# A change to a kernel

A Trainium2 kernel in raw Bass. Each change is traced through the code before it is run; then its result is given, and at the end why.

## The inputs

From the reference program:

~~~python
D_MODEL = 1024
BATCH = 1
SEQ = 1024
DEPTH = 1
D_MIX = D_MODEL
RWKV_HEAD = 64
RWKV_HEADS = 8
RWKV_WIDTH = RWKV_HEADS * RWKV_HEAD
DECAY_LORA = 64
ICLR_LORA = 64
GATE_LORA = 128
MLA_HEADS = 8
MLA_NOPE = 64
MLA_ROPE = 32
MLA_V = 64
MLA_WIDTH = MLA_HEADS * MLA_V
Q_LORA = 384
KV_LORA = 256
ROPE_BASE = 10000.0
ATTN_BLOCK = 128
D_FF = 4 * D_MODEL
ALPHA = (2 * DEPTH) ** 0.25
BETA = (8 * DEPTH) ** -0.25
LN_EPS = 1e-5
RMS_EPS = 1e-6
GN_EPS = 64e-5
RWKV_SPLITS = [RWKV_WIDTH, RWKV_WIDTH, RWKV_WIDTH, DECAY_LORA, ICLR_LORA, GATE_LORA]
MLA_SPLITS = [Q_LORA, KV_LORA, MLA_ROPE]
RWKV_COLS = sum(RWKV_SPLITS)
MLA_COLS = sum(MLA_SPLITS)
IN_COLS = RWKV_COLS + MLA_COLS
kernel_name = "hymba_rwkv7_mla_deepnorm_layer"
_drawn_inputs = setup_inputs
def setup_inputs(seed: int = 0) -> dict:
    key = jax.random.key(seed)
    ks = jax.random.split(key, 26)
    f32 = jnp.float32
    nrm = lambda k, shape, s: jax.random.normal(k, shape, f32) * s
    L = DEPTH
    x = jax.random.normal(ks[0], (BATCH, SEQ, D_MODEL), f32)
    offset = jax.random.randint(ks[1], (BATCH, 1), 0, 4096, dtype=jnp.int32)
    positions = (offset + jnp.arange(SEQ, dtype=jnp.int32)[None, :]).astype(jnp.int32)
    return {
        "x": x,
        "positions": positions,
        "w_in": nrm(ks[2], (L, D_MODEL, IN_COLS), D_MODEL ** -0.5),
        "shift_mu": jax.random.uniform(ks[3], (L, RWKV_COLS), f32),
        "decay_w0": jax.random.uniform(ks[4], (L, RWKV_WIDTH), f32, -5.0, 1.0),
        "decay_w2": nrm(ks[5], (L, DECAY_LORA, RWKV_WIDTH), 0.1),
        "iclr_a0": nrm(ks[6], (L, RWKV_WIDTH), 0.5),
        "iclr_a2": nrm(ks[7], (L, ICLR_LORA, RWKV_WIDTH), 0.1),
        "gate_g2": nrm(ks[8], (L, GATE_LORA, RWKV_WIDTH), GATE_LORA ** -0.5),
        "k_k": 0.85 + nrm(ks[9], (L, RWKV_WIDTH), 0.05),
        "k_a": 1.0 + nrm(ks[10], (L, RWKV_WIDTH), 0.05),
        "r_k": nrm(ks[11], (L, RWKV_HEADS, RWKV_HEAD), 0.1),
        "lnx_g": 1.0 + nrm(ks[12], (L, RWKV_WIDTH), 0.1),
        "lnx_b": nrm(ks[13], (L, RWKV_WIDTH), 0.01),
        "q_norm_g": 1.0 + nrm(ks[14], (L, Q_LORA), 0.1),
        "w_uq": nrm(ks[15], (L, Q_LORA, MLA_HEADS * (MLA_NOPE + MLA_ROPE)), Q_LORA ** -0.5),
        "kv_norm_g": 1.0 + nrm(ks[16], (L, KV_LORA), 0.1),
        "w_ukv": nrm(ks[17], (L, KV_LORA, MLA_HEADS * (MLA_NOPE + MLA_V)), KV_LORA ** -0.5),
        "w_out": nrm(ks[18], (L, D_MIX, D_MODEL), BETA * D_MIX ** -0.5),
        "ln1_g": 1.0 + nrm(ks[19], (L, D_MODEL), 0.1),
        "ln1_b": nrm(ks[20], (L, D_MODEL), 0.01),
        "w_ffn1": nrm(ks[21], (L, D_MODEL, D_FF), D_MODEL ** -0.5),
        "w_ffn2": nrm(ks[22], (L, D_FF, D_MODEL), BETA * D_FF ** -0.5),
        "ln2_g": 1.0 + nrm(ks[23], (L, D_MODEL), 0.1),
        "ln2_b": nrm(ks[24], (L, D_MODEL), 0.01),
    }
def setup_inputs(seed=0):
    import zlib
    import numpy as np
    out = dict(_drawn_inputs(seed))
    spreads = {}
    factors = {'decay_w2': 5.632,
     'k_k': 61.592,
     'k_a': 17.667,
     'lnx_g': 8.275,
     'lnx_b': 64.0,
     'q_norm_g': 8.0,
     'kv_norm_g': 7.917,
     'ln1_b': 5.671,
     'ln2_b': 5.711}
    for name, (base, spread) in spreads.items():
        noise = np.random.default_rng([zlib.crc32(name.encode()), seed]).standard_normal(out[name].shape)
        drawn = base * np.exp(spread * noise) if base else spread * noise
        out[name] = __import__('jax').numpy.asarray(drawn.astype(out[name].dtype))
    for name, factor in factors.items():
        out[name] = (out[name] * factor).astype(out[name].dtype)
    return out
~~~

## The kernel

This version passes the check below. Parts that the changes do not touch are left out, as marked.

~~~python
from contextlib import ExitStack
import numpy as np
import concourse.bass as bass
from concourse import mybir
ALU = mybir.AluOpType
ACT = mybir.ActivationFunctionType
F32 = mybir.dt.float32
F32R = mybir.dt.float32r
I32 = mybir.dt.int32
AX_X = mybir.AxisListType.X
P = 128
D = 1024
S = 1024
KT = D // P
TT = S // P
HALF = 512
# ... lines 17 to 20 left out
RT = RW // P
# ... lines 22 to 28 left out
CH = 64
NC_ = S // CH
EXP_M05 = float(np.exp(-0.5))
SCALE = float((HD + ROPE) ** -0.5)
# ... lines 33 to 36 left out
C_KK = C_A0 + RT
# ... lines 38 to 50 left out
class Steps:
    def __init__(self, sem):
        self.sem, self.base, self.n = sem, 0, 0
    def on(self, eng):
        self.eng, self.base, self.n = eng, self.base + self.n, 0
        return self
    def mark(self, ins):
        ins.then_inc(self.sem, 1)
        self.n += 1
        return self.n
    def wait(self, n=None):
        self.eng.wait_ge(self.sem, self.base + (self.n if n is None else n))
# ... lines 63 to 71 left out
    def at(self, name, kb, shape, dtype=F32):
        return self.nc.alloc_sbuf_tensor_at(name, shape, dtype, offset=BASE + int(kb * KB))
def sems(nc, ctx, *names):
    return [ctx.enter_context(nc.semaphore(n)) for n in names]
# ... lines 76 to 96 left out
        last = nc.tensor.matmul(out[:, c, tt, :], square[:, tt * P:(tt + 1) * P], ones_block[:, 0:P:HD],
                                start=True, stop=True)
    return last
def project_in(nc, mem, k, x, w_in, positions):
# ... lines 101 to 127 left out
    with ExitStack() as ctx:
        consts_in, cols_in, xT_ready, xhi_done, xlo_done, keep_done = sems(
# ... lines 130 to 143 left out
        def _(sp):
# ... lines 145 to 153 left out
            sp.dma_start(pos[:], positions.to_broadcast([P, S])).then_inc(pos_in, 16)
# ... lines 155 to 206 left out
        def _(act):
# ... lines 208 to 212 left out
            act.wait_ge(keep_done, 1)
            def pair(i, trip):
                for j in range(2):
                    act.wait_ge(slab_mm[j], trip + 1)
                    nc.scalar.activation(hT[:, 2 * i + j, :], ps[:, 2 * j:2 * j + 2, :].rearrange("p b n -> p (b n)"),
                                         ACT.Identity, scale=keep[:, bass.ds(2 * i + j, 1)]).then_inc(h_scaled[j], 1)
# ... lines 219 to 233 left out
            for n, (_, _, _, width) in enumerate(LATENTS):
                act.wait_ge(sum_mm, n + 1)
                act.wait_ge(init, 2)
                nc.scalar.activation(root[n][:], ps[:, 4 + 2 * n:6 + 2 * n, :].rearrange("p b n -> p (b n)"), ACT.Sqrt,
                                     scale=1.0 / width, bias=rms_eps[:]).then_inc(rooted, 1)
# ... lines 239 to 243 left out
            for c in range(RT):
                nc.scalar.activation(key_square[c][:], hT[:, T_K + c, :], ACT.Square,
                                     scale=cols[:, C_KK + c:C_KK + c + 1]).then_inc(keys_squared, 1)
# ... lines 247 to 252 left out
        def _(dve):
# ... lines 254 to 259 left out
            def mix(j, i, trip):
                dve.wait_ge(h_scaled[j], trip + 1)
                flat = ps[:, 2 * j:2 * j + 2, :].rearrange("p b n -> p (b n)")
                nc.vector.scalar_tensor_tensor(hT[:, 2 * i + j, 1:S], flat[:, 0:S - 1],
                                               cols[:, bass.ds(C_MU + 2 * i + j, 1)], hT[:, 2 * i + j, 1:S],
                                               ALU.mult, ALU.add).then_inc(h_mixed[j], 1)
# ... lines 266 to 269 left out
            def angles():
# ... lines 271 to 274 left out
                step.wait()
                step.mark(V.tensor_scalar(a, a, col(C_FREQ), None, ALU.mult))
                step.wait()
                step.mark(V.tensor_scalar(u, a, 1.0 / PI2, MAGIC, ALU.mult, ALU.add))
                step.wait()
                step.mark(V.tensor_scalar(u, u, MAGIC, None, ALU.subtract))
                for c in (C1, C2, C3):
                    step.wait()
                    step.mark(V.scalar_tensor_tensor(a, u, -c, a, ALU.mult, ALU.add))
                step.wait()
                step.mark(V.tensor_scalar(a, a, PI_BELOW, -PI_BELOW, ALU.min, ALU.max))
                step.wait()
                step.mark(V.scalar_tensor_tensor(turns[pe32, :], trig[pe32, :], -1.0, trig[pe32, :], ALU.mult, ALU.max))
                step.wait()
                V.tensor_scalar(trig[pe32, :], turns[pe32, :], -1.0, float(np.pi / 2), ALU.mult, ALU.add)\
                    .then_inc(sin_in, 1)
            def add_squares():
                for j in range(2):
                    dve.wait_ge(h_mixed[j], early)
                for n, (_, tiles, _, _) in enumerate(LATENTS):
                    dve.wait_ge(squared, n + 1)
                    for c in range(1, tiles):
                        if c > 1:
                            step.wait()
# ... lines 299 to 302 left out
            def rotate_key():
# ... lines 304 to 306 left out
                step.wait()
                step.mark(V.tensor_tensor(key_rot[pe32, :], hT[pe32, T_PE, :], trig[pe32, :], ALU.mult))
                step.mark(V.tensor_tensor(turns[pe32, :], hT[sw32, T_PE, :], trig[sw32, :], ALU.mult))
                step.wait()
                V.tensor_tensor(key_rot[pe32, :], key_rot[pe32, :], turns[pe32, :], ALU.add).then_inc(rotated, 1)
# ... lines 312 to 327 left out
            nc.vector.tensor_scalar(keep[:], cols[:, C_MU:C_MU + SLABS], -1.0, 1.0, ALU.mult, ALU.add)\
                .then_inc(keep_done, 1)
# ... lines 330 to 332 left out
            for a, b, extra in ((0, 1, angles), (1, 2, rotate_key), (2, 4, lambda: invert(0)),
                                (4, 5, lambda: (step.wait(), normalise(0), invert(1))),
                                (5, 6, lambda: (step.wait(), normalise(1)))):
# ... lines 336 to 340 left out
            step.wait()
# ... lines 342 to 344 left out
def mla(nc, mem, k, t):
    hT, cols, ident, ps = k.hT, k.cols, k.ident, k.ps
    ym_hi, ym_lo = k.ym_hi, k.ym_lo
# ... lines 348 to 369 left out
    T = ((2, 3), (4, 5))
# ... lines 371 to 376 stand in the diff
    TAKES += [(qt, (0, 1) if qt >= TT // 2 else ((TT - 1 - qt) % 2,)) for qt in S_ORDER] + [("m", (0, 1))]
# ... lines 378 to 382 left out
        return sum(b in banks for _, banks in TAKES[:names.index(what)])
# ... lines 384 to 390 stand in the diff
            "b_m_ready")
# ... lines 392 to 399 left out
        def _(sp):
            def load(h, p):
                sp.dma_start(w_uq[p][:], t["w_uq"][h]).then_inc(w_in[p], 16)
                sp.dma_start(w_ukv[p][:], t["w_ukv"][h]).then_inc(w_in[p], 16)
# ... lines 404 to 409 stand in the diff
                    load(2 * i + p, p)
        @block.tensor
        def _(pe):
# ... lines 413 to 425 left out
            def k_item(h, p):
                pe.wait_ge(q_pe_done, h + 1)
# ... lines 428 to 442 left out
            def s_item(h, p, qt):
# ... lines 444 to 446 left out
                for n, b in enumerate(BANKS[qt]):
                    take(h, qt, b)
                    keys = slice(n * HALF, min((n + 1) * HALF, (qt + 1) * P))
# ... lines 450 to 464 left out
            def st(h, p, kt):
# ... lines 466 to 470 left out
                for b in range(2):
# ... lines 472 to 476 left out
                    keys = slice(kt * P, (kt + 1) * P)
# ... lines 478 to 533 left out
        def _(act):
            def front(h, p, n):
                if n == 0:
                    for b in range(2):
                        act.wait_ge(item[b], USES[b] * h + nth("q", b) + 1)
                    nc.scalar.activation(q_hi[p][lo64, :], flat(A, lo64), ACT.Copy).then_inc(q_hi_done, 1)
                    if not (type(h) is int and h == 0):
                        act.wait_ge(q_ready, h)
                    nc.scalar.activation(q_pe[hi64, :], flat(A, hi64), ACT.Copy).then_inc(q_pe_done, 1)
                if n == 1:
                    for b in range(2):
                        act.wait_ge(item[b], USES[b] * h + nth("k", b) + 1)
                    nc.scalar.activation(k_hi[p][lo64, :], flat(A, lo64), ACT.Copy).then_inc(k_hi_done, 1)
# ... lines 547 to 553 left out
            def sweep(h, p, more):
                for kt in range(TT):
                    act.wait_ge(st_ready, TT * h + kt + 1)
                    act.wait_ge(pv_done, TT * h + kt - 2 + PROBS_FREE)
                    nc.scalar.activation(probs[kt % 3][:, kt * P:S], flat(T[kt % 2])[:, kt * P:S], ACT.Exp,
                                         scale=SCALE).then_inc(exp_done, 1)
# ... lines 560 to 569 left out
                nc.scalar.activation(att[:], flat(O), ACT.Copy).then_inc(o_read, 1)
# ... lines 571 to 577 left out
            sweep(NH - 1, 1, False)
        @block.vector
# ... lines 580 to 585 stand in the diff
            for p in range(2):
                last = V.tensor_tensor(k_lo[p][pe32, :], k.key_rot[pe32, :], k_hi[p][pe32, :].bitcast(F32), ALU.subtract)
# ... lines 588 to 596 left out
            def front_q(h, p, first=False):
                dve.wait_ge(q_hi_done, h + 1)
                low_part(q_lo[p], q_hi[p])
                dve.wait_ge(q_pe_done, h + 1)
# ... lines 601 to 609 left out
            def maxima(h, p):
                for qt in S_ORDER:
                    for n, b in enumerate(BANKS[qt]):
# ... lines 613 to 618 left out
                step.wait()
# ... lines 620 to 627 left out
            def leave(h, p):
                step.wait()
# ... lines 630 to 633 left out
            step.wait()
# ... lines 635 to 654 left out
        def _(pool):
            step = k.pool_steps.on(pool)
            G = nc.gpsimd
            def rotate(h, p):
                pool.wait_ge(rot_ready, 2 * h + 2)
                step.mark(G.tensor_tensor(q_hi[p][pe32, :], rot_a[pe32, :], rot_b[pe32, :], ALU.add))
                step.mark(G.tensor_tensor(rot_a[pe32, :], rot_a[pe32, :], rot_b[pe32, :], ALU.add))
                step.wait()
                G.tensor_tensor(q_lo[p][pe32, :], rot_a[pe32, :], q_hi[p][pe32, :].bitcast(F32), ALU.subtract)\
                    .then_inc(q_ready, 1)
            def store(h, p, i):
                rows = slice(64 * p, 64 * p + 64)
                pool.wait_ge(y_ready, h + 1 + ATT_FREE)
                step.mark(G.tensor_tensor(ym_hi[rows, i, :], y_full[rows, :], ones[rows, 0:1].to_broadcast([64, S]),
                                          ALU.mult))
                step.wait()
                G.tensor_tensor(ym_lo[rows, i, :], y_full[rows, :], ym_hi[rows, i, :].bitcast(F32), ALU.subtract)\
# ... lines 672 to 680 left out
            step.wait()
# ... lines 682 to 687 left out
            with pool.Fori(0, NH // 2 - 1) as i:
                step.enter(i, 6)
                for p in range(2):
# ... lines 691 to 696 stand in the diff
    step.mark(V.reciprocal(k.att_recip[0:HD, :], k.att[rows, :]))
    step.wait()
    step.mark(V.tensor_tensor(k.att_y[rows, :], k.att[0:HD, :], k.att_recip[0:HD, :], ALU.mult))
    step.wait()
    step.mark(V.tensor_copy(k.ym_hi[rows, tile, :], k.att_y[rows, :]))
    step.wait()
    step.mark(V.tensor_tensor(k.ym_lo[rows, tile, :], k.att_y[rows, :], k.ym_hi[rows, tile, :].bitcast(F32), ALU.subtract))
def widened(stats, wide, c):
    src = stats[:, c, :, :].rearrange("p t h -> p (t h)").rearrange("p (a o) -> p a o", o=1)
    return wide[:].rearrange("p (a d) -> p a d", d=HD), src.to_broadcast([P, 2 * TT, HD])
def spread_stats(nc, outs, wide, ident):
    for tt in range(TT):
        at = tt % 4 * P
        last = nc.tensor.matmul(outs[tt // 4][:, at:at + P], wide[:, tt * P:(tt + 1) * P], ident[:], start=True, stop=True)
    return last
SB = 16
def matrices(x):
    return x.rearrange("(c m p r j) -> c m p r j", c=RT, m=NC_, p=2, j=CH)[:, :, :, 0:CH, :]
def rwkv_inputs(nc, mem, k, t):
# ... lines 716 to 718 left out
    logw = [mem.at(f"logw{j}", 102 + 4 * j, [P, S]) for j in range(2)]
    rate = [mem.at(f"rate{j}", 110 + 4 * j, [P, S]) for j in range(RT)]
# ... lines 721 to 734 stand in the diff
    spare = mem.at("spare", 4.75, [P, 1])
    k.own_merge = mem.at("own_merge", 153, [P, 12, CH], I32)
    k.eye = mem.at("eye", 156, [P, CH])
    beta, cum, kk = k.beta, k.cum, k.kk
    flat = lambda b: ps[:, b:b + 2, :].rearrange("p b n -> p (b n)")
    SPREAD = (6, 4)
    with ExitStack() as ctx:
# ... lines 742 to 767 stand in the diff
            sp.dma_start(k.gate[:], t["gate_g2"]).then_inc(later_in, 16)
            sp.dma_start(k.chunk_mask[:], t["chunk_mask"]).then_inc(later_in, 16)
            for p in range(2):
# ... lines 771 to 803 stand in the diff
        def _(pe):
            def lora(c):
                for n, (done, free) in enumerate(((z_mm, logw_done), (a_mm, rate_done))):
# ... lines 807 to 811 left out
                    last.then_inc(done, 1)
# ... lines 813 to 822 stand in the diff
            pe.wait_ge(tanh_done, 1)
            lora(0)
# ... lines 825 to 839 stand in the diff
            for c in range(RT):
                act.wait_ge(z_mm, c + 1)
                if c >= 2:
                    act.wait_ge(cum_done, c - 1)
                nc.scalar.activation(logw[c % 2][:], flat(0), ACT.Sigmoid, bias=cols[:, C_W0 + c:C_W0 + c + 1])\
                    .then_inc(logw_done, 1)
                act.wait_ge(a_mm, c + 1)
                nc.scalar.activation(beta[:, c, :], flat(2), ACT.Sigmoid, bias=cols[:, C_A0 + c:C_A0 + c + 1])\
                    .then_inc(rate_done, 1)
                act.wait_ge(rate_done, c + 1)
                act.wait_ge(keep_done, 1)
                nc.scalar.activation(rate[c][:], beta[:, c, :], ACT.Identity, scale=cols[:, C_KA + c:C_KA + c + 1],
                                     bias=keep_a[:, c:c + 1]).then_inc(key_rate, 1)
# ... lines 853 to 870 stand in the diff
            V.tensor_scalar(keep_a[:], cols[:, C_KA:C_KA + RT], -1.0, 1.0, ALU.mult, ALU.add).then_inc(keep_done, 1)
            out, src = widened(norm, wide[0], 0)
            V.tensor_copy(out, src).then_inc(wide_done, 1)
# ... lines 874 to 881 stand in the diff
                dve.wait_ge(key_rate, c + 1)
                dve.wait_ge(spread, c + 1)
                V.scalar_tensor_tensor(kk[:, c, :], hT[:, T_K + c, :], cols[:, C_KK + c:C_KK + c + 1],
                                       flat(SPREAD[c % 2]), ALU.mult, ALU.mult).then_inc(kk_done, 1)
                dve.wait_ge(kk_done, c + 1)
                V.scalar_tensor_tensor(beta[:, c, :], beta[:, c, :], -1.0, kk[:, c, :], ALU.mult, ALU.mult)\
                    .then_inc(beta_done, 1)
            def decay_keys(c):
# ... lines 890 to 896 stand in the diff
                dve.wait_ge(later_in, 96)
# ... lines 898 to 910 stand in the diff
            decay_sum(2)
# ... lines 912 to 929 stand in the diff
                pool.wait_ge(key_rate, c + 1)
                pool.wait_ge(kk_done, c + 1)
                nc.gpsimd.tensor_tensor(hT[:, T_K + c, :], hT[:, T_K + c, :], rate[c][:], ALU.mult)\
                    .then_inc(blend_done, 1)
            def widen(c):
                pool.wait_ge(wide_done, c)
                if c >= 2:
                    pool.wait_ge(spread, c - 1)
                out, src = widened(norm, wide[c % 2], c)
                nc.gpsimd.tensor_copy(out, src).then_inc(wide_done, 1)
            def undecay_beta(c):
# ... lines 941 to 965 stand in the diff
    at = [94.0]
    def new(name, shape, dtype=F32, copies=1):
        out = []
        size = -(-int(np.prod(shape[1:])) * 4 // 32) * 32 / KB
        for n in range(copies):
            out.append(mem.at(f"{name}{n}", at[0], shape, dtype))
            at[0] += size
        return out if copies > 1 else out[0]
    tile = [P, RT, CH]
    decay = new("decay", tile, copies=3)
    undecay = new("undecay", tile, copies=2)
    kd = new("k_undecayed", tile, copies=2)
    rd = new("r_decayed", tile, copies=3)
    ks = new("k_scores", [P, RT, 2, CH], copies=2)
# ... lines 980 to 983 left out
    bk_tok = new("bk_tok", [P, 2, RT, CH], copies=2)
# ... lines 985 to 992 left out
    own = (slice(0, 64), slice(64, P))
# ... lines 994 to 996 left out
    cols = lambda c: slice(c * CH, (c + 1) * CH)
    view = lambda bank, n=RT, at=0: ps[:, bank, at * CH:(at + n) * CH].rearrange("p (c n) -> p c n", n=CH)
    now = lambda m: slice(m * CH, (m + 1) * CH)
    with ExitStack() as ctx:
# ... lines 1001 to 1019 left out
        def _(pe):
# ... lines 1021 to 1069 left out
            def scores_step(m):
                q, a = m % 2, m % 3
                pe.wait_ge(kd_ready, m + 1)
                pe.wait_ge(rd_ready, m + 1)
                if m >= 1:
                    pe.wait_ge(sc_ready, m)
                for c in range(RT):
                    for p in range(2):
                        mm(ps[own[p], B_KS, cols(2 * c + A_)], kd[q][own[p], c, :], kk_all[own[p], c, now(m)],
                           start=True, stop=True)
                    for p in range(2):
                        mm(ps[own[p], B_KS, cols(2 * c + R)], kd[q][own[p], c, :], rd[a][own[p], c, :],
                           start=True, stop=True)
                    for p in range(2):
                        last = mm(ps[own[p], B_B, cols(c)], beta[own[p], c, now(m)], rd[a][own[p], c, :],
                                  start=True, stop=True)
                last.then_inc(scores_mm, 1)
            def transposes(m):
                q = m % 2
                if m >= 1:
                    pe.wait_ge(tok_ready, m)
                for c in range(RT):
                    for p in range(2):
                        mm(ps[own[p], B_BKT, cols(B * RT + c)], beta[own[p], c, now(m)], k.eye[own[p], :],
                           start=True, stop=True)
                    for p in range(2):
                        mm(ps[own[p], B_BKT, cols(K * RT + c)], kd[q][own[p], c, :], k.eye[own[p], :],
                           start=True, stop=True)
                    for p in range(2):
                        last = mm(ps[own[p], B_V, cols(c)], hT[own[p], T_V + c, now(m)], k.eye[own[p], :],
                                  start=True, stop=True)
                last.then_inc(tr_done, 1)
            def product(bank, lhsT, rhs_of, at=0):
                for c in range(RT):
                    for p in range(2):
                        last = mm(ps[own[p], bank, cols(at + c)], lhsT[own[p], c, :], rhs_of[own[p], c, :],
                                  start=True, stop=True)
                return last
            def stage(m, chain, ahead):
                n, z = m - 1, m % 3
                if ahead:
# ... lines 1111 to 1114 left out
                if ahead:
# ... lines 1116 to 1122 left out
                if ahead:
# ... lines 1124 to 1127 left out
                if ahead:
                    pe.wait_ge(t1_out, LEVELS * m + 2)
                    pe.wait_ge(xt_up, LEVELS * m + 1)
# ... lines 1131 to 1139 stand in the diff
        def _(act):
            A = nc.scalar.activation
            def exp_step(m):
# ... lines 1143 to 1146 left out
                A(decay[m % 3][:], cum[:, :, now(m)], ACT.Exp, scale=-EXP_M05)
                A(undecay[m % 2][:], cum[:, :, now(m)], ACT.Exp, scale=EXP_M05).then_inc(exps, 1)
# ... lines 1149 to 1161 left out
            def tokens_step(m):
                act.wait_ge(tr_done, m + 1)
                if m >= 2:
                    act.wait_ge(y_mm, m - 1)
                A(v_tok[m % 2][:], view(B_V), ACT.Copy).then_inc(v_ready, 1)
# ... lines 1167 to 1172 stand in the diff
                if m < NC_ - 1:
                    exp_step(m + 1)
                if m:
                    u_step(m - 1)
                if m < NC_:
# ... lines 1178 to 1184 stand in the diff
            V = nc.vector
            step = k.dve_steps.on(dve)
            def r_step(m):
# ... lines 1188 to 1190 left out
                V.tensor_tensor(rd[m % 3][:], hT[:, T_R:T_R + RT, now(m)], decay[m % 3][:], ALU.mult)\
# ... lines 1192 to 1197 left out
            def state_out(n):
                dve.wait_ge(s_mm, n + 1)
                step.mark(V.tensor_tensor(state_sum[:], state[n % 2][:], view(B_SA), ALU.add))
                step.wait()
                if n >= 1:
                    dve.wait_ge(y_mm, n)
                V.tensor_tensor(state[1 - n % 2][:], state_sum[:],
                                decay[n % 3][:, :, CH - 1:CH].to_broadcast([P, RT, CH]), ALU.mult)\
                    .then_inc(state_ready, 1)
            def merged(x, l, transposed):
                m01 = merge[:, 2 * l + transposed:2 * l + transposed + 1, :].to_broadcast([P, RT, CH])
                return V.copy_predicated(x[:], m01, view(B_X, at=transposed * XT0))
            def mask_step(m):
                q = m % 2
                dve.wait_ge(scores_mm, m + 1)
                if m >= 2:
                    dve.wait_ge(y_mm, m - 1)
                both = mask[:].rearrange("p (o n) -> p o n", o=1).to_broadcast([P, RT, P])
                until = mask[:, CH:P].rearrange("p (o n) -> p o n", o=1).to_broadcast([P, RT, CH])
                V.tensor_tensor(ks[q][:].rearrange("p c a t -> p c (a t)"),
                                ps[:, B_KS, :].rearrange("p (c n) -> p c n", n=P), both, ALU.mult)
# ... lines 1219 to 1224 stand in the diff
                if m < NC_:
                    dve.wait_ge(xt_mm, LEVELS * m + 1)
# ... lines 1227 to 1229 left out
                    state_out(m - 1)
                if m < NC_:
# ... lines 1232 to 1237 stand in the diff
        @block.gpsimd
        def _(pool):
            G = nc.gpsimd
            for m in range(NC_):
# ... lines 1242 to 1245 left out
                G.tensor_tensor(kd[m % 2][:], hT[:, T_K:T_K + RT, now(m)], undecay[m % 2][:], ALU.mult)\
                    .then_inc(kd_ready, 1)
def rwkv_outputs(nc, mem, k, t):
# ... lines 1249 to 1252 left out
    scale = mem.at("gn_scale", 158, [P, RT, TT, 2])
    gn_eps = mem.at("gn_eps", 4.5, [P, 1])
    flat = lambda b: ps[:, b:b + 2, :].rearrange("p b n -> p (b n)")
    MEAN, DOT, VAR = 0, 2, 4
    SPREAD, GATE = (0, 2), (4, 6)
    var = ps[:, VAR, 0:RT * TT * 2].rearrange("p (c t h) -> p c t h", c=RT, t=TT)
    with ExitStack() as ctx:
        init, mean_mm, dot_in, dot_mm, gate_mm, dev, bonus, sq_done, var_mm = sems(
            nc, ctx, "e_init", "e_mean_mm", "e_dot_in", "e_dot_mm", "e_gate_mm", "e_dev", "e_bonus", "e_sq", "e_var_mm")
        root_done, scaled, spread, done, hi_done, lo_done, wide_done, w_out_in = sems(
# ... lines 1263 to 1265 left out
        def _(sp):
            for kt, raw in enumerate(k.wout_raw):
# ... lines 1268 to 1270 left out
        def _(pe):
# ... lines 1272 to 1289 left out
            for c in range(RT):
# ... lines 1291 to 1300 left out
                spread_stats(nc, [ps[:, b, :], ps[:, b + 1, :]], square[c % 2], ident).then_inc(spread, 1)
        @block.scalar
        def _(act):
# ... lines 1304 to 1310 left out
            nc.scalar.activation(scale[:], var, ACT.Sqrt, scale=1.0 / HD, bias=gn_eps[:]).then_inc(root_done, 1)
            act.wait_ge(scaled, 1)
            for c in range(RT + 1):
                if c < RT:
                    if c >= 2:
                        act.wait_ge(spread, c - 1)
# ... lines 1317 to 1322 left out
        def _(dve):
# ... lines 1324 to 1330 left out
            for c in range(RT):
                dve.wait_ge(mean_mm, c + 1)
                V.scalar_tensor_tensor(y[:, c, :], flat(MEAN), -1.0 / HD, y[:, c, :], ALU.mult, ALU.add).then_inc(dev, 1)
# ... lines 1334 to 1336 left out
                V.tensor_tensor(dot[c][:], flat(DOT), hT[:, T_V + c, :], ALU.mult).then_inc(bonus, 1)
            dve.wait_ge(root_done, 1)
            V.reciprocal(scale[:], scale[:]).then_inc(scaled, 1)
            for c in range(RT):
                dve.wait_ge(spread, c + 1)
                step.mark(V.scalar_tensor_tensor(y[:, c, :], y[:, c, :], cols[:, C_LG + c:C_LG + c + 1],
                                                 flat(SPREAD[c % 2]), ALU.mult, ALU.mult))
                step.wait()
                step.mark(V.scalar_tensor_tensor(y[:, c, :], y[:, c, :], cols[:, C_LB + c:C_LB + c + 1], dot[c][:],
                                                 ALU.add, ALU.add))
                step.wait()
# ... lines 1348 to 1350 left out
                V.tensor_tensor(full[c % 2][:], flat(GATE[c % 2]), y[:, c, :], ALU.mult).then_inc(done, 1)
# ... lines 1352 to 1360 left out
def layer_norm_stats(nc, dve, step, rows, stats, mean_var):
    a = step.mark(nc.vector.bn_stats(stats[:, 0, :], rows[:, 0:HALF]))
    step.mark(nc.vector.bn_stats(stats[:, 1, :], rows[:, HALF:D]))
    step.wait()
    return nc.vector.bn_aggr(mean_var, stats[:].rearrange("p a n -> p (a n)"))
def mix_out(nc, mem, k, t):
# ... lines 1367 to 1378 left out
    with ExitStack() as ctx:
# ... lines 1380 to 1387 left out
        def _(sp):
# ... lines 1389 to 1391 left out
            sp.dma_start(gain[:], t["ln"][0:1, :].to_broadcast([P, D])).then_inc(rows_in, 16)
            sp.dma_start(bias[:], t["ln"][1:2, :].to_broadcast([P, D])).then_inc(rows_in, 16)
# ... lines 1394 to 1412 left out
            def transposes(h):
                pe.wait_ge(mixed, 6 if h == 0 else TT)
                pe.wait_ge(normed, (4, TT - 1)[h])
                if h:
                    pe.wait_ge(last_normed, 1)
                for kt in range(KT):
                    n = h * KT + kt
                    if n >= 4:
                        pe.wait_ge(xlo_done, n - 3)
                    for tt in range(4):
                        last = nc.tensor.transpose(ps[:, n % 4, tt * P:(tt + 1) * P],
                                                   x1[:, 4 * h + tt, kt * P:(kt + 1) * P], k.ident[:])
                    last.then_inc(xT_ready, 1)
# ... lines 1426 to 1447 left out
        def _(dve):
# ... lines 1449 to 1459 left out
            def low(h):
# ... lines 1461 to 1465 left out
            def normalise(tt):
                dve.wait_ge(sd_done, tt + 1)
                step.mark(V.reciprocal(sd[:, tt:tt + 1], sd[:, tt:tt + 1]))
                step.wait()
# ... lines 1470 to 1490 left out
            step.wait()
            V.scalar_tensor_tensor(last, last, sd[:, tt], bias[:], ALU.mult, ALU.add).then_inc(last_normed, 1)
            low(1)
        @block.gpsimd
        def _(pool):
# ... lines 1496 to 1498 left out
            for tt in range(TT - 1):
                pool.wait_ge(scaled, tt + 1)
                step.mark(G.tensor_tensor(x1[:, tt, :], x1[:, tt, :], gain[:], ALU.mult))
                step.wait()
                G.tensor_tensor(x1[:, tt, :], x1[:, tt, :], bias[:], ALU.add).then_inc(normed, 1)
def ffn(nc, mem, k, t, out):
# ... lines 1505 to 1524 left out
    flat = lambda b: ps[:, b:b + 2, :].rearrange("p b n -> p (b n)")
    with ExitStack() as ctx:
# ... lines 1527 to 1544 left out
        def _(sp):
            load2 = lambda g: sp.dma_start(w2_raw[:], t["w_ffn2"][g]).then_inc(w2_in, 16)
            load2(0)
            sp.dma_start(gain[:], t["ln"][2:3, :].to_broadcast([P, D])).then_inc(rows_in, 16)
            sp.dma_start(bias[:], t["ln"][3:4, :].to_broadcast([P, D])).then_inc(rows_in, 16)
# ... lines 1550 to 1591 left out
        def _(act):
            A = nc.scalar.activation
            act.sem_inc(relu_done, SLAB_FREE)
            def first(g, q):
                for j in range(GRP):
                    act.wait_ge(slab_mm[j], g + 1)
                    act.wait_ge(relu_free, GRP * (g - 1) + j + 1 + GRP)
                    A(relu[j][:], flat(2 * j), ACT.Relu).then_inc(relu_done, 1)
# ... lines 1600 to 1606 left out
            def scale(tt):
# ... lines 1608 to 1617 left out
        def _(dve):
# ... lines 1619 to 1636 left out
            def add(g, n):
# ... lines 1638 to 1640 left out
                return V.tensor_tensor(piece, ps[:, 4 + n % 4, :], piece, ALU.add).then_inc(added, 1)
# ... lines 1642 to 1660 left out
            step.wait()
# ... lines 1662 to 1669 left out
            def invert(tt):
                dve.wait_ge(sd_done, tt + 1)
                step.mark(V.reciprocal(sd[:, tt:tt + 1], sd[:, tt:tt + 1]))
                step.wait()
                V.scalar_tensor_tensor(mean_var[:, tt, 1:2], mean_var[:, tt, 0:1], -1.0, sd[:, tt:tt + 1],
                                       ALU.mult, ALU.mult).then_inc(inverted, 1)
            def finish(tt):
# ... lines 1677 to 1681 left out
                step.wait()
# ... lines 1683 to 1693 left out
        def _(pool):
# ... lines 1695 to 1697 left out
            for tt in (tt for tt in range(TT) if tt not in BY_DVE):
                pool.wait_ge(scaled, count(tt, False))
                step.mark(G.tensor_tensor(acc[:, tt, :], acc[:, tt, :], gain[:], ALU.mult))
                step.wait()
                G.tensor_tensor(acc[:, tt, :], acc[:, tt, :], bias[:], ALU.add).then_inc(normed[0], 1)
def build(nc, t, out, debug=None):
    mem = Memory(nc)
# ... lines 1705 to 1712 left out
    k.ym_lo = mem.at("ym_lo", 22, [P, RT, S], F32R)
    k.beta = mem.at("beta", 159, [P, RT, S])
    k.cum = mem.at("cum", 175, [P, RT, S])
    k.kk = mem.at("kk", 191, [P, RT, S])
# ... lines 1717 to 1738 left out
    with ExitStack() as ctx:
        k.dve_steps, k.pool_steps = (Steps(s) for s in sems(nc, ctx, "dve_steps", "pool_steps"))
# ... lines 1741 to 1754 left out
    last = np.concatenate([np.zeros((D, HD), np.float32), pe, pe[:, swap]], axis=1)
# ... lines 1756 to 1799 left out
~~~

## The check

Each version is built for the chip and then run in the instruction-level simulator with its race detector on. The run must end, and the outputs must be finite and agree with the reference within bounds. A version can fail by a data race, a semaphore race, a deadlock, NaN or inf, wrong values, a read of memory that it has not written, or a refusal by the build. The simulator fills memory that was never written with NaN and refuses most reads of bytes that still belong to an earlier tile.

## Change 1, to the kernel above

~~~diff
--- before.py
+++ after.py
@@ -371,6 +371,11 @@
     flat = lambda pair, rows=slice(0, P): ps[rows, pair[0]:pair[0] + 2, :].rearrange("p b n -> p (b n)")
     lo64, hi64, pe32, sw32 = slice(0, 64), slice(64, 128), slice(64, 96), slice(96, 128)
     ONE = slice(96, 97)
+    k.low_d, k.inv_d, k.inv_t_d = (nc.dram_tensor(n, [RT * P * SB * (CH + 1)], F32, kind="Internal").ap()
+                                   for n in ("low_d", "inv_d", "inv_t_d"))
+    zeros = ym_lo[:, RT - 1, :].bitcast(F32)
+    clear_parts = [rows[a:min(a + P, rows.shape[0]), :] for rows in (x.rearrange("(a d) -> a d", d=S) for x in (k.inv_d, k.inv_t_d))
+                   for a in range(0, rows.shape[0], P)]
     TURNS = {0: ("q", None), 1: ("k", None), 2: ("v", 7), 3: (6, 5), 4: (4, 3), 5: (2, 1), 6: (0, "m")}
     S_ORDER = [x for j in sorted(TURNS) for x in TURNS[j] if type(x) is int]
     TAKES = [("q", (0, 1)), ("k", (0, 1)), ("v", (0,))]
@@ -384,7 +389,7 @@
     with ExitStack() as ctx:
         in_sem, trig_ready, key_ready, causal_rr, ones_set = sems(
             nc, ctx, "b_in", "b_trig_ready", "b_key_ready", "b_causal_r", "b_ones_set")
-        q_pe_done, = sems(nc, ctx, "b_q_pe_done")
+        q_pe_done, zeroed, zeros_out = sems(nc, ctx, "b_q_pe_done", "b_zeroed", "b_zeros_out")
         w_in = sems(nc, ctx, "b_w_in0", "b_w_in1")
         q_hi_done, k_hi_done, rot_ready, q_ready, m_ready = sems(
             nc, ctx, "b_q_hi_done", "b_k_hi_done", "b_rot_ready", "b_q_ready",
@@ -404,6 +409,9 @@
             load(0, 0)
             sp.dma_start(causal[:], t["causal"]).then_inc(in_sem, 16)
             load(1, 1)
+            sp.wait_ge(zeroed, 1)
+            for part in clear_parts:
+                sp.dma_start(part, zeros[0:part.shape[0], :]).then_inc(zeros_out, 16)
             with sp.Fori(1, NH // 2) as i:
                 for p in range(2):
                     sp.wait_ge(item[0], USES[0] * (2 * i + p - 2) + nth("v", 0) + 1)
@@ -580,6 +588,7 @@
         def _(dve):
             step = k.dve_steps.on(dve)
             V = nc.vector
+            V.memset(zeros, 0.0).then_inc(zeroed, 1)
             for p in range(2):
                 step.mark(V.tensor_copy(k_hi[p][pe32, :], k.key_rot[pe32, :]))
             step.wait()
@@ -691,6 +700,7 @@
                     rotate(2 * i + 2 + p, p)
                     store(2 * i + p, p, i)
                 step.leave(NH // 2 - 1)
+            pool.wait_ge(zeros_out, 16 * len(clear_parts))
             store(NH - 2, 0, NH // 2 - 1)
 def last_head_leaves(nc, k, step):
     V, rows, tile = nc.vector, slice(HD, P), RT - 1
@@ -721,14 +731,11 @@
     norm = k.key_norm
     wide = [mem.at(f"norm_wide{c}", 126 + 4 * c, [P, S]) for c in range(2)]
     low = [mem.at(f"low_keys{j}", 134 + 4 * j, [P, NC_, CH]) for j in range(2)]
-    decay = mem.at("decay_tile", 142, [P, NC_, CH])
-    undecay = mem.at("undecay_tile", 146, [P, NC_, CH])
-    solve = [mem.at(f"solve{e}", kb, [P, SB, SB]) for e, kb in enumerate((150, 152))]
-    solved = [mem.at(f"solved{e}", kb, [P, SB, SB]) for e, kb in enumerate((151, 156.25))]
-    outer = [mem.at(f"outer{e}", 157.25 + 0.25 * e, [P, 64]) for e in range(2)]
-    zeros = mem.at("zeros", 187, [P, S])
-    k.low_d, k.inv_d, k.inv_t_d = (nc.dram_tensor(n, [RT * P * SB * (CH + 1)], F32, kind="Internal").ap()
-                                   for n in ("low_d", "inv_d", "inv_t_d"))
+    decay = [mem.at(f"decay_tile{j}", kb, [P, NC_, CH]) for j, kb in enumerate((142, 102))]
+    undecay = [mem.at(f"undecay_tile{j}", kb, [P, NC_, CH]) for j, kb in enumerate((146, 106))]
+    solve = mem.at("solve", 126, [P, RT, SB, SB])
+    solved = mem.at("solved", 130, [P, RT, SB, SB])
+    outer = mem.at("outer", 150, [P, RT, 64])
     blocks = lambda x, c: x.rearrange("(c n e) -> c n e", c=RT, n=P)[c][:, 0:SB * CH]\
         .rearrange("n (i j) -> n i j", j=CH)[:, :, 0:SB]
     keep_a = mem.at("keep_a", 4.25, [P, RT])
@@ -742,26 +749,12 @@
         loaded, tanh_done, z_mm, a_mm, logw_done, rate_done, spread, cum_done = sems(
             nc, ctx, "c_loaded", "c_tanh", "c_z_mm", "c_a_mm", "c_logw", "c_rate", "c_spread", "c_cum")
         kk_done, wide_done, blend_done, later_in = sems(nc, ctx, "c_kk_done", "c_wide", "c_blend", "c_later_in")
-        keep_done, key_rate, zeroed, zeros_out, decayed, keys_decayed, beta_done, beta_ready = sems(
-            nc, ctx, "c_keep", "c_key_rate", "c_zeroed", "c_zeros_out", "c_decayed", "c_keys_decayed", "c_beta",
+        keep_done, key_rate, decayed, keys_decayed, beta_done, beta_ready = sems(
+            nc, ctx, "c_keep", "c_key_rate", "c_decayed", "c_keys_decayed", "c_beta",
             "c_beta_ready")
         low_mm, low_ready, low_out, x_out = sems(nc, ctx, "c_low_mm", "c_low_ready", "c_low_out", "c_x_out")
-        solve_in = sems(nc, ctx, "c_solve_in0", "c_solve_in1")
-        solve_done = sems(nc, ctx, "c_solved0", "c_solved1")
+        solve_in, solve_done = sems(nc, ctx, "c_solve_in", "c_solved")
         block = ctx.enter_context(nc.Block())
-        def solve_blocks(V, e, step):
-            g, x, tmp = solve[e], solved[e], outer[e]
-            for j in range(SB - 2, 0, -1):
-                shape = [P, j, SB - 1 - j]
-                part = tmp[:, 0:j * (SB - 1 - j)].rearrange("p (a b) -> p a b", a=j)
-                step.mark(V.tensor_tensor(part, g[:, 0:j, j:j + 1].to_broadcast(shape),
-                                          g[:, j:j + 1, j + 1:SB].to_broadcast(shape), ALU.mult))
-                step.wait()
-                step.mark(V.tensor_tensor(g[:, 0:j, j + 1:SB], g[:, 0:j, j + 1:SB], part, ALU.add))
-                step.wait()
-            step.mark(V.memset(g[:].rearrange("p a b -> p (a b)")[:, 0:SB * SB:SB + 1], 1.0))
-            step.wait()
-            V.tensor_copy(x[:], g[:].rearrange("p a b -> p b a")).then_inc(solve_done[e], 1)
         @block.sync
         def _(sp):
             sp.dma_start(w_lora[:], t["w_lora"]).then_inc(loaded, 16)
@@ -771,33 +764,22 @@
                 own = slice(64 * p, 64 * p + 64)
                 sp.dma_start(k.own_merge[own, :, :], t["merge"][own, :, own]).then_inc(later_in, 16)
                 sp.dma_start(k.eye[own, :], t["ident"][own, own]).then_inc(later_in, 16)
-            sp.wait_ge(zeroed, 1)
-            for x in (k.inv_d, k.inv_t_d):
-                rows = x.rearrange("(a d) -> a d", d=S)
-                for a in range(0, rows.shape[0], P):
-                    n = min(P, rows.shape[0] - a)
-                    sp.dma_start(rows[a:a + n, :], zeros[0:n, :]).then_inc(zeros_out, 16)
-            def low_rows(c):
+            for c in range(RT):
                 sp.wait_ge(low_ready, c + 1)
                 for p in range(2):
                     own = slice(64 * p, 64 * p + 64)
                     sp.dma_start(matrices(k.low_d)[c, :, p].rearrange("m r j -> r m j"), low[c % 2][own, :, :])\
                         .then_inc(low_out, 16)
-                sp.wait_ge(low_out, 32 * (c + 1))
-                if c >= 2:
-                    sp.wait_ge(x_out, 32 * (c - 1))
-                sp.dma_start(solve[c % 2][:], blocks(k.low_d, c)).then_inc(solve_in[c % 2], 16)
-            def solved_out(c):
-                sp.wait_ge(solve_done[c % 2], c // 2 + 1)
-                sp.dma_start(blocks(k.inv_t_d, c), solve[c % 2][:]).then_inc(x_out, 16)
-                sp.dma_start(blocks(k.inv_d, c), solved[c % 2][:]).then_inc(x_out, 16)
+                if c == 1:
+                    sp.wait_ge(spread, RT)
+                if c:
+                    sp.wait_ge(low_out, 32 * c)
+                    sp.dma_start(solve[:, c - 1, :, :], blocks(k.low_d, c - 1)).then_inc(solve_in, 16)
+            sp.wait_ge(low_out, 32 * RT)
+            sp.dma_start(solve[:, RT - 1, :, :], blocks(k.low_d, RT - 1)).then_inc(solve_in, 16)
+            sp.wait_ge(solve_done, 1)
             for c in range(RT):
-                low_rows(c)
-                if c == 0:
-                    sp.wait_ge(zeros_out, 16 * 10)
-                else:
-                    solved_out(c - 1)
-            solved_out(RT - 1)
+                sp.dma_start(blocks(k.inv_t_d, c), solve[:, c, :, :]).then_inc(x_out, 16)
             sp.wait_ge(x_out, 32 * RT)
             sp.wait_ge(later_in, 96)
         @block.tensor
@@ -813,10 +795,12 @@
             def low_products(c):
                 pe.wait_ge(keys_decayed, c + 1)
                 pe.wait_ge(beta_ready, c + 1)
+                if c >= 2:
+                    pe.wait_ge(low_ready, c - 1)
                 for m in range(NC_):
                     for own in (slice(0, 64), slice(64, P)):
                         at = slice(m * CH, (m + 1) * CH)
-                        last = nc.tensor.matmul(flat(SPREAD[c % 2])[own, at], beta[own, c, at], kk[own, c, at],
+                        last = nc.tensor.matmul(flat(2 * (c % 2))[own, at], beta[own, c, at], kk[own, c, at],
                                                 start=True, stop=True)
                 last.then_inc(low_mm, 1)
             pe.wait_ge(loaded, 16)
@@ -825,15 +809,14 @@
             for c in range(RT):
                 if c < RT - 1:
                     lora(c + 1)
-                if c >= 2:
-                    low_products(c - 2)
                 pe.wait_ge(wide_done, c + 1)
                 if c >= 2:
-                    pe.wait_ge(low_ready, c - 1)
+                    pe.wait_ge(kk_done, c - 1)
                 b = SPREAD[c % 2]
                 spread_stats(nc, [ps[:, b, :], ps[:, b + 1, :]], wide[c % 2], ident).then_inc(spread, 1)
-            low_products(RT - 2)
-            low_products(RT - 1)
+            pe.wait_ge(rate_done, RT)
+            for c in range(RT):
+                low_products(c)
         @block.scalar
         def _(act):
             nc.scalar.activation(hT[0:64, T_WA, :], hT[0:64, T_WA, :], ACT.Tanh).then_inc(tanh_done, 1)
@@ -853,18 +836,22 @@
             nc.scalar.activation(hT[:, T_G, :], hT[:, T_G, :], ACT.Sigmoid)
             for c in range(RT):
                 act.wait_ge(cum_done, c + 1)
-                if c:
-                    act.wait_ge(keys_decayed, c)
-                    act.wait_ge(beta_ready, c)
+                if c == 1:
+                    act.wait_ge(cum_done, RT)
+                if c >= 2:
+                    act.wait_ge(keys_decayed, c - 1)
+                    act.wait_ge(beta_ready, c - 1)
                 tile = cum[:, c, :].rearrange("p (n t) -> p n t", t=CH)
-                nc.scalar.activation(decay[:], tile, ACT.Exp, scale=-EXP_M05).then_inc(decayed, 1)
-                nc.scalar.activation(undecay[:], tile, ACT.Exp, scale=EXP_M05).then_inc(decayed, 1)
+                nc.scalar.activation(decay[c % 2][:], tile, ACT.Exp, scale=-EXP_M05).then_inc(decayed, 1)
+                nc.scalar.activation(undecay[c % 2][:], tile, ACT.Exp, scale=EXP_M05).then_inc(decayed, 1)
+            act.wait_ge(solve_done, 2)
+            for c in range(RT):
+                act.dma_start(blocks(k.inv_d, c), solved[:, c, :, :]).then_inc(x_out, 16)
         @block.vector
         def _(dve):
             V = nc.vector
             step = k.dve_steps.on(dve)
             V.memset(k.one[:], 1.0)
-            V.memset(zeros[:], 0.0).then_inc(zeroed, 1)
             step.mark(V.memset(reset[:], 1.0))
             step.wait()
             V.memset(reset[:].rearrange("p (n c) -> p n c", c=CH)[:, :, 0:1], 0.0)
@@ -874,8 +861,6 @@
             last_head_leaves(nc, k, step)
             def decay_sum(c):
                 dve.wait_ge(logw_done, c + 1)
-                if c == RT - 1:
-                    dve.wait_ge(zeros_out, 16 * 10)
                 V.tensor_tensor_scan(cum[:, c, :], reset[:], logw[c % 2][:], 0.0, ALU.mult, ALU.add).then_inc(cum_done, 1)
             def keys(c):
                 dve.wait_ge(rate_done, c + 1)
@@ -890,7 +875,7 @@
                 dve.wait_ge(decayed, 2 * c + 1)
                 dve.wait_ge(beta_done, c + 1)
                 tile = kk[:, c, :].rearrange("p (n t) -> p n t", t=CH)
-                V.tensor_tensor(tile[:, :, 1:CH], tile[:, :, 1:CH], decay[:, :, 0:CH - 1], ALU.mult)\
+                V.tensor_tensor(tile[:, :, 1:CH], tile[:, :, 1:CH], decay[c % 2][:, :, 0:CH - 1], ALU.mult)\
                     .then_inc(keys_decayed, 1)
             def mask_low(c):
                 dve.wait_ge(low_mm, c + 1)
@@ -898,13 +883,23 @@
                 if c >= 2:
                     dve.wait_ge(low_out, 32 * (c - 1))
                 strict = k.chunk_mask[:, 0:CH].rearrange("p (o n) -> p o n", o=1).to_broadcast([P, NC_, CH])
-                V.tensor_tensor(low[c % 2][:], flat(SPREAD[c % 2]).rearrange("p (n t) -> p n t", t=CH), strict,
+                V.tensor_tensor(low[c % 2][:], flat(2 * (c % 2)).rearrange("p (n t) -> p n t", t=CH), strict,
                                 ALU.mult).then_inc(low_ready, 1)
-            def solve_odd(c):
-                dve.wait_ge(solve_in[1], 16 * (c // 2 + 1))
-                if c >= 2:
-                    dve.wait_ge(x_out, 32 * (c - 1))
-                solve_blocks(V, 1, step)
+            def solve_blocks():
+                dve.wait_ge(solve_in, 16 * RT)
+                for j in range(SB - 2, 0, -1):
+                    shape = [P, RT, j, SB - 1 - j]
+                    part = outer[:, :, 0:j * (SB - 1 - j)].rearrange("p c (a b) -> p c a b", a=j)
+                    step.mark(V.tensor_tensor(part, solve[:, :, 0:j, j:j + 1].to_broadcast(shape),
+                                              solve[:, :, j:j + 1, j + 1:SB].to_broadcast(shape), ALU.mult))
+                    step.wait()
+                    rest = solve[:, :, 0:j, j + 1:SB]
+                    step.mark(V.tensor_tensor(rest, rest, part, ALU.add))
+                    step.wait()
+                flat_rows = solve[:].rearrange("p c a b -> p c (a b)")
+                V.memset(flat_rows[:, :, 0:SB * SB:SB + 1], 1.0).then_inc(solve_done, 1)
+                dve.wait_ge(solve_done, 1)
+                V.tensor_copy(solved[:], solve[:].rearrange("p c a b -> p c b a")).then_inc(solve_done, 1)
             decay_sum(0)
             decay_sum(1)
             keys(0)
@@ -912,18 +907,17 @@
             keys(1)
             decay_sum(3)
             decay_keys(0)
+            keys(2)
             decay_keys(1)
             mask_low(0)
-            keys(2)
-            mask_low(1)
             keys(3)
             decay_keys(2)
+            mask_low(1)
+            decay_keys(3)
+            mask_low(2)
+            mask_low(3)
             V.tensor_tensor(hT[:, T_K + RT - 1, :], hT[:, T_K + RT - 1, :], rate[RT - 1][:], ALU.mult)
-            mask_low(2)
-            decay_keys(3)
-            solve_odd(1)
-            mask_low(3)
-            solve_odd(3)
+            solve_blocks()
         @block.gpsimd
         def _(pool):
             def blend(c):
@@ -941,25 +935,15 @@
                 pool.wait_ge(decayed, 2 * c + 2)
                 pool.wait_ge(beta_done, c + 1)
                 tile = beta[:, c, :].rearrange("p (n t) -> p n t", t=CH)
-                nc.gpsimd.tensor_tensor(tile, tile, undecay[:], ALU.mult).then_inc(beta_ready, 1)
-            def solve_even(c):
-                pool.wait_ge(solve_in[0], 16 * (c // 2 + 1))
-                if c >= 2:
-                    pool.wait_ge(x_out, 32 * (c - 1))
-                solve_blocks(nc.gpsimd, 0, step)
-            step = k.pool_steps.on(pool)
+                nc.gpsimd.tensor_tensor(tile, tile, undecay[c % 2][:], ALU.mult).then_inc(beta_ready, 1)
             widen(1)
+            blend(0)
             widen(2)
             widen(3)
-            blend(0)
-            undecay_beta(0)
+            for c in range(RT):
+                undecay_beta(c)
             blend(1)
-            undecay_beta(1)
-            undecay_beta(2)
             blend(2)
-            undecay_beta(3)
-            solve_even(0)
-            solve_even(2)
 def rwkv_chunks(nc, mem, k):
     ident, ps = k.ident, k.ps
     hT, cum, kk_all, beta, mask, merge = k.hT, k.cum, k.kk, k.beta, k.chunk_mask, k.own_merge
@@ -1131,9 +1115,11 @@
                     product(B_X, prod, inv_t[z], XT0).then_inc(xt_mm, 1)
                 if chain:
                     y_step(n)
-                if ahead:
+                if ahead and m:
                     scores_step(m)
                     transposes(m)
+            scores_step(0)
+            transposes(0)
             for m in range(NC_ + 1):
                 stage(m, m > 0, m < NC_)
         @block.scalar
@@ -1167,6 +1153,7 @@
                 A(bk_tok[m % 2][:].rearrange("p a c n -> p (a c) n"), view(B_BKT, 2 * RT), ACT.Copy)\
                     .then_inc(tok_ready, 1)
             exp_step(0)
+            tokens_step(0)
             for m in range(NC_ + 1):
                 if m < NC_:
                     product_out(LEVELS * m)
@@ -1178,7 +1165,7 @@
                     product_out(LEVELS * m + 1)
                 if m:
                     y_leave(m - 1)
-                if m < NC_:
+                if 0 < m < NC_:
                     tokens_step(m)
         @block.vector
         def _(dve):
@@ -1219,6 +1206,7 @@
                 V.tensor_tensor(bs[q][:], view(B_B), until, ALU.mult).then_inc(sc_ready, 1)
             V.memset(state[0][:], 0.0).then_inc(state_ready, 1)
             r_step(0)
+            mask_step(0)
             for m in range(NC_ + 1):
                 if m:
                     rhs_out(m - 1)
@@ -1232,6 +1220,7 @@
                     dve.wait_ge(xt_mm, LEVELS * m + 2)
                     dve.wait_ge(xt_up, LEVELS * m + 1)
                     merged(inv_t[m % 3], FIRST + 1, 1).then_inc(xt_up, 1)
+                if 0 < m < NC_:
                     mask_step(m)
                 if m < NC_ - 1:
                     r_step(m + 1)
~~~

### Trace

1. Hunks in order.
- mla setup: `k.low_d`, `k.inv_d`, `k.inv_t_d` are created here; `zeros` becomes `ym_lo[:, RT - 1, :]` viewed as F32; `clear_parts` is a list.
- mla semaphores: `zeroed` and `zeros_out` are added.
- mla sync: the clearing DMAs. mla vector: the memset. mla pool: a wait before the last `store`.
- rwkv_inputs buffers: two `decay`/`undecay` tiles (142/102, 146/106 KiB); one `solve` (126), one `solved` (130), one `outer` (150).
- rwkv_inputs semaphores: `solve_in` and `solve_done` become single; the zero pair leaves.
- rwkv_inputs sync: the loop issues low rows for c, then loads `solve` for c-1. x_out is split between the sync and scalar queues.
- rwkv_inputs tensor: `low_products` uses banks `2 * (c % 2)` and runs after all spreads; the spread's guard becomes `kk_done`.
- rwkv_inputs scalar, vector, pool: new guards, a batched solve, a new order.
- rwkv_chunks: step 0 of scores, transposes, tokens and mask is hoisted before the loop.

2. Clearing. Each inverse holds 4·128·16·65 = 532480 floats, which is 520 rows of 1024, so the parts are 128, 128, 128, 128 and 8. Two tensors give 10 DMAs and 160 increments. The pool waits `16 * len(clear_parts)` = 160, the full total. Could a store reach row 3 of `ym_lo` early? The loop `Fori(0, NH // 2 - 1)` uses i = 0, 1, 2; only `store(NH - 2, 0, 3)` writes row 3, and it follows the wait. The memset precedes the DMAs through `sp.wait_ge(zeroed, 1)`. Other uses of that address inside mla lie in omitted lines. `SB` and `CH` are globals set before the call.

3. Space in rwkv_inputs. `decay[1]` at 102–106 lies on `logw0`, and `undecay[1]` at 106–110 on `logw1`. When does scalar write them? At c = 1, after `act.wait_ge(cum_done, RT)`, so all four scans have read `logw`. `solve` is 4·256·4 = 4 KiB at 126–130, over `wide[0]`; `solved` at 130–134 lies over `wide[1]`. Their readers are the four spreads, and sync waits `sp.wait_ge(spread, RT)` before the first load. `outer` is 1 KiB at 150–151, below `own_merge` at 153; its longest part is 7·8 = 56 of 64 entries.

4. Reuse of the decay tiles. At c = 2 scalar waits `keys_decayed` 1 and `beta_ready` 1, the vector and pool readers of tile 0; at c = 3 it waits 2 and 2 for tile 1. Both tiles are guarded.

5. PSUM. `low_products(0)` writes banks 0–1 and `low_products(1)` banks 2–3, formerly only LoRA outputs. `pe.wait_ge(rate_done, RT)` covers scalar's reads of `flat(2)`. Its reads of `flat(0)` are covered because `keys_decayed` 1 follows `decay_sum(3)` on vector, which waited `logw_done` 4. For c = 2 and 3, `pe.wait_ge(low_ready, c - 1)` orders the mask's read first. Spread banks are guarded by `kk_done` c-1, whose increment is attached to the instruction that reads them.

6. Deadlock. Vector stops at `mask_low(0)` for `low_mm` 1. Tensor needs spread(3), which needs `wide_done` 4 and `kk_done` 2, both already reachable: keys 0 and 1 are done, and pool passes blend(0), widen(2), widen(3). `undecay_beta(0)` gives `beta_ready` 1. Then keys(3) finds `spread` 4. `decay_keys(2)` needs `decayed` 5, which needs `keys_decayed` 1 and `beta_ready` 1. The last trip, `undecay_beta(3)`, needs `decayed` 8 and `beta_done` 4, both met. No cycle appears.

7. The low rows on sync. Trip c = 0: `sp.wait_ge(low_ready, 1)`, then two DMAs, each `.then_inc(low_out, 16)`, and no wait on their completion. Trip c = 1: `sp.wait_ge(low_ready, 2)`, two more DMAs on the same `low_out`, then `sp.wait_ge(spread, RT)` and `sp.wait_ge(low_out, 32 * c)`, that is 32. By then four DMAs, worth 64, may be in flight. Can increments of the c = 1 pair satisfy the 32 meant for the c = 0 pair?

8. Does anything make the first pair finish before the second is issued? `low_ready` 2 comes from `mask_low(1)`, whose guard `dve.wait_ge(low_out, 32 * (c - 1))` applies only for c >= 2. `spread` comes from tensor and knows nothing of these DMAs. So nothing does. The Trainium skill's DMA page says completion is not FIFO per issuing engine, and that two DMAs in flight on one semaphore let a lower threshold pass before the earlier transfer has landed. The old code waited `32 * (c + 1)` immediately after each pair, so every threshold was exact; that wait is what the hunk removed.

9. Consequence. After the ambiguous 32, sync issues `solve[:, 0, :, :]` from `blocks(k.low_d, 0)`, reading DRAM that the c = 0 pair may still be writing. Trip c = 2 repeats it: six DMAs issued, wait 64. Trip c = 3: eight issued, wait 96. Only the final `32 * RT` = 128 is exact. Vector has the same fault in `mask_low(2)`: it waits 32 before overwriting `low[0]`, while the c = 1 pair may supply those increments and `low[0]` is still being read. `mask_low(3)` waits 64 likewise.

10. The batched solve. `solve_in` waits 64 after four loads, exact. Access patterns are partition plus three free dimensions, SBUF only, with a step wait between dependent operations. The diagonal 0:256:17 has 16 elements. `solve_done` goes 1, then 2, and vector waits 1 before the second is issued. `x_out` collects 4·16 from sync and 4·16 from scalar; the one wait is 128, the total, so mixing the queues is harmless. The scalar queue is a legal DMA issuer.

11. Hoisted chunk 0. Tensor runs `scores_step(0)` and `transposes(0)` once, and the loop excludes zero with `if ahead and m`. Scalar and vector match with `tokens_step(0)`, `mask_step(0)` and `0 < m < NC_`, so each semaphore counts as before. `mask_step(0)` waits `scores_mm` 1, which needs `rd_ready` from the preceding `r_step(0)` and `kd_ready` from pool. Whether step-0 banks are shared with the stage's first products lies in omitted lines.

12. Weighing. Buffers, banks and wait cycles hold on the printed lines. The fault is `sp.wait_ge(low_out, 32 * c)`, placed after pair c is issued: on every schedule the threshold can be met by different increments, and no other ordering rescues it. The DRAM race on `low_d` and the SBUF race on `low` follow from that ambiguous wait, so a semaphore race is expected to be reported first. The remaining doubt is whether the detector treats same-queue completions as ordered.

Verdict before the run: it fails with a semaphore race (chance of passing: 14 in 100).

### Result

The version failed with a semaphore race.

~~~text
SemaphoreRace: DVE (I-3076) waits for semaphore $188 c_low_out >= 32, which can be met by SP (I-2722) (incremented it to 16), SP (I-2723) (incremented it to 32) and also by SP (I-2725) (incremented it to 48), SP (I-2726) (incremented it to 64): on hardware the wait may pass after either.
~~~

## Trying a fix

Steps 8 and 9 found this fault. I-3076 is the wait for 32 in `mask_low(2)`; I-2722 and I-2723 are the c = 0 pair, I-2725 and I-2726 the c = 1 pair. Each parity of c needs its own counter, which keeps the loads of `solve` late.

~~~diff
--- before.py
+++ after.py
@@ -753,5 +753,6 @@
             nc, ctx, "c_keep", "c_key_rate", "c_decayed", "c_keys_decayed", "c_beta",
             "c_beta_ready")
-        low_mm, low_ready, low_out, x_out = sems(nc, ctx, "c_low_mm", "c_low_ready", "c_low_out", "c_x_out")
+        low_mm, low_ready, x_out = sems(nc, ctx, "c_low_mm", "c_low_ready", "c_x_out")
+        low_out = sems(nc, ctx, "c_low_out0", "c_low_out1")
         solve_in, solve_done = sems(nc, ctx, "c_solve_in", "c_solved")
         block = ctx.enter_context(nc.Block())
@@ -770,11 +771,11 @@
                     own = slice(64 * p, 64 * p + 64)
                     sp.dma_start(matrices(k.low_d)[c, :, p].rearrange("m r j -> r m j"), low[c % 2][own, :, :])\
-                        .then_inc(low_out, 16)
+                        .then_inc(low_out[c % 2], 16)
                 if c == 1:
                     sp.wait_ge(spread, RT)
                 if c:
-                    sp.wait_ge(low_out, 32 * c)
+                    sp.wait_ge(low_out[(c - 1) % 2], 32 * ((c + 1) // 2))
                     sp.dma_start(solve[:, c - 1, :, :], blocks(k.low_d, c - 1)).then_inc(solve_in, 16)
-            sp.wait_ge(low_out, 32 * RT)
+            sp.wait_ge(low_out[(RT - 1) % 2], 32 * (RT // 2))
             sp.dma_start(solve[:, RT - 1, :, :], blocks(k.low_d, RT - 1)).then_inc(solve_in, 16)
             sp.wait_ge(solve_done, 1)
@@ -882,5 +883,5 @@
                 dve.wait_ge(later_in, 96)
                 if c >= 2:
-                    dve.wait_ge(low_out, 32 * (c - 1))
+                    dve.wait_ge(low_out[c % 2], 32 * (c // 2))
                 strict = k.chunk_mask[:, 0:CH].rearrange("p (o n) -> p o n", o=1).to_broadcast([P, NC_, CH])
                 V.tensor_tensor(low[c % 2][:], flat(2 * (c % 2)).rearrange("p (n t) -> p n t", t=CH), strict,
~~~

Pair 2 is issued after `low_ready` 3, hence after the vector wait for 32 on counter 0, and after sync's own wait for it; pair 3 stands likewise to counter 1. Sync's thresholds are 32, 32, 64 and finally 64, each the full count issued on that counter. One more semaphore is used, fewer than the change released. No wait cycle is added. What remains is a second fault in left-out lines, such as aliases of `ym_lo` or the hoisted chunk step. Chance of passing: 80 in 100.

The patched version passed the check.

The run confirms the two counters under the simulator; it does not try the patched version on a chip. The patch cures the fault and keeps the late loads of `solve`, giving up one semaphore. "Each parity of c needs its own counter" is too strong: `sp.wait_ge(low_out, 32 * (c + 1))` straight after each pair would mend it too, at the cost of the overlap between pairs.

## Why change 1 failed

For a wait for at least a count, an increment that it does not count but that could help meet it in place of a counted one is safe only when ordered after the wait or after the increments it counted. The Trainium skill's DMA page gives the ground: completion is not FIFO per issuing engine. Before the change, sync's full wait after each pair held back the next pair. A chip could be harmed too (not run).

The trace in hindsight. The forecast was right. Steps 7 and 8 decided it, and they hold. The wait in the message is the one in step 9, `mask_low(2)` waiting 32, rather than step 7's sync wait; both have the same cause, and both are exact in the patched version. Step 12 is wrong to derive the SBUF race on `low` from sync's wait: that race comes from vector's own waits in `mask_low`, as step 9 says. The recounts hold: 520 rows, 160 clearing increments, 128 on `low_out` in all in the failing version. The result settles step 12's doubt for this wait: the detector does not treat the increments of these two pairs of DMAs, issued from SP with no wait on the first pair between them, as ordered. Steps 2 and 11 leave points open on left-out lines; the patched version passed with them as they are.

To carry over. When a change lets a second DMA group be issued before the first is waited for, recheck every wait on their shared semaphore, on other engines too: a threshold below the total then in flight does not show that the first group landed.
